# A change to a kernel

A Trainium2 kernel in raw Bass. Each change is traced through the code before it is run; then its result is given, and at the end why.

## The inputs

From the reference program:

~~~python
D_MODEL = 2048
BATCH = 1
SEQ = 256
DEPTH = 1
DEC_BATCH = 8
DEC_SEQ = 4
PAST_LEN = 1024
PAGE_SIZE = 128
HEAD_DIM = 128
A_GROUPS = ((128, 1), (512, 4), (2048, 16))
A_HPG = 2
A_HEADS = A_HPG * len(A_GROUPS)
A_QBLK = 128
B_HEADS = 4
B_BLOCK = 256
B_TOPK = 3
B_QBLK = 128
C_CHUNK = 128
C_GROUPS = 4
C_GROUP_DIM = 128
C_WIDTH = C_GROUPS * C_GROUP_DIM
D_WINDOWS = (2, 4, 8, 16)
D_GROUP_DIM = 128
D_WIDTH = len(D_WINDOWS) * D_GROUP_DIM
D_STATE = max(D_WINDOWS) - 1
D_FF = 5632
CONV_W = 3
REL_BUCKETS = 32
REL_MAX_EXACT = 16
REL_MAX_DIST = 2048
N_BIAS_HEADS = A_HEADS + B_HEADS
N_BRANCH = 4
EPS = 1e-6
NEG = -1e30
A_W = A_HEADS * HEAD_DIM
A_OUT = A_HPG * HEAD_DIM
B_W = B_HEADS * HEAD_DIM
OFF_AQ = 0
OFF_AK = OFF_AQ + A_W
OFF_AV = OFF_AK + A_W
OFF_BQ = OFF_AV + A_W
OFF_BK = OFF_BQ + B_W
OFF_BV = OFF_BK + B_W
OFF_C = OFF_BV + B_W
OFF_D = OFF_C + 2 * C_WIDTH
OFF_G = OFF_D + D_WIDTH
N_IN = OFF_G + N_BRANCH * D_MODEL
~~~

The reference program's inputs, by name, type and shape:

~~~text
x_prompt: float32 [1, 256, 2048]
x_sample: float32 [8, 4, 2048]
cache_win0: float32 [1, 8, 128, 2, 2, 128]
cache_win1: float32 [1, 8, 512, 2, 2, 128]
cache_win2: float32 [1, 8, 1024, 2, 2, 128]
cache_k: float32 [1, 80, 128, 4, 128]
cache_v: float32 [1, 80, 128, 4, 128]
page_table: int32 [8, 8]
state_pool: float32 [1, 8, 15, 512]
state_conv: float32 [1, 8, 2, 11264]
rel_bias_table: float32 [32, 10]
norm_mix_pre: float32 [1, 2048]
w_in: float32 [1, 2048, 13568]
c_ln_g: float32 [1, 512]
c_ws: float32 [1, 4, 128, 128]
c_bs: float32 [1, 4, 128]
d_w: float32 [1, 4, 128, 128]
d_scale: float32 [1, 512]
p_a: float32 [1, 256, 2048]
p_b: float32 [1, 512, 2048]
p_c: float32 [1, 512, 2048]
p_d: float32 [1, 512, 2048]
w_o: float32 [1, 2048, 2048]
norm_mix_post: float32 [1, 2048]
norm_ffn_pre: float32 [1, 2048]
w_up: float32 [1, 2048, 11264]
conv_w: float32 [1, 3, 11264]
conv_b: float32 [1, 11264]
w_down: float32 [1, 5632, 2048]
norm_ffn_post: float32 [1, 2048]
~~~

## The kernel

This version passes the check below. Parts that the changes do not touch are left out, as marked.

~~~python
from contextlib import ExitStack
import numpy as np
import concourse.bass as bass
from concourse import mybir
F32 = mybir.dt.float32
F32R = mybir.dt.float32r
I32 = mybir.dt.int32
ALU = mybir.AluOpType
ACT = mybir.ActivationFunctionType
AX = mybir.AxisListType
P = 128
D_MODEL, KC = 2048, 16
# ... lines 13 to 16 left out
A_HEADS, B_HEADS, HPG = 6, 4, 2
N_HEADS = A_HEADS + B_HEADS
# ... lines 19 to 35 left out
SEG = 4
UNIT_COLS = 512
N_RAW, N_SPLIT = 4, 2
N_UROW = 6
# ... lines 40 to 51 left out
        self.sem, self.known, self.key = sem, known, key
        self.n, self.round = 0, None
    def step(self, name, by=1):
        self.n += by
        self.known[self.key, name] = (self.n, self.round)
        return by
# ... lines 58 to 63 left out
    def at(self, name, i=None, back=0):
        n, loop = self.known.get((self.key, name), (1, None))
        if loop is None:
            return n
        per = self.known.get((self.key, "per", loop), 0)
        n -= back * per
        assert n >= 0, (self.key, name)
        return n if i is None else i * per + n
# ... lines 72 to 108 left out
def build(nc, known, d, o, ctx):
# ... lines 110 to 112 left out
    CH = TOK * 4
    R_XN = base
    R_Z = R_XN + 2 * KC * CH
    R_RAW = R_Z + 49152
    R_SPLIT = R_RAW + N_RAW * 8192
    R_M = R_SPLIT + 2 * N_SPLIT * 8192
    R_VTOK = R_M + N_O * CH
    R_U = R_VTOK + 2 * 1280 * 4 + 256
    R_SMALL = R_M + 2 * KC * CH
# ... lines 122 to 129 left out
        at = small[0]
        small[0] += (n + 31) // 32 * 32
        return sb(name, shape, dt, at)
    xn_hi = sb("xn_hi", [P, KC, TOK], F32R, R_XN)
    xn_lo = sb("xn_lo", [P, KC, TOK], F32R, R_XN + KC * CH)
    Z = sb("Z", [P, N_MIX, TOK], F32, R_Z)
    w_raw = [sb(f"w_raw{s}", [P, SEG, UNIT_COLS], F32, R_RAW + 8192 * s) for s in range(N_RAW)]
    w_hi = [sb(f"w_hi{s}", [P, SEG, UNIT_COLS], F32R, R_SPLIT + 8192 * s) for s in range(N_SPLIT)]
    w_lo = [sb(f"w_lo{s}", [P, SEG, UNIT_COLS], F32R, R_SPLIT + 8192 * (N_SPLIT + s)) for s in range(N_SPLIT)]
    x_nat = sb("x_nat", [P, 3, D_MODEL], F32, R_Z)
    xw = sb("xw", [P, KC, TOK], F32, R_Z + 3 * D_MODEL * 4)
    sq_n = sb("sq_n", [P, 2, 4, 512], F32, R_SPLIT + 8192 * N_SPLIT)
    sq_s = sb("sq_s", [NS, D_MODEL], F32, R_SPLIT + 8192)
    oh_prompt = sb("oh_prompt", [33, 4, 384], F32, R_Z + 3 * D_MODEL * 4 + KC * CH)
    x_T = sb("x_T", [P, KC, TOK], F32, R_M)
    prow = sb("prow", [88, 4, P], F32, R_M + KC * CH)
    nrow = sb("nrow", [72, P], F32, R_M + KC * CH + 2048)
    tabx = sb("tabx", [33, N_HEADS, P], F32, R_M + KC * CH + 2560)
    urow = sb("urow", [P, N_UROW, 384], F32, R_U)
    U = sb("U", [P, N_HEADS, 256], F32, R_U)
# ... lines 150 to 184 left out
    M_hi = sb("M_hi", [P, KC, TOK], F32R, R_M)
    M_lo = sb("M_lo", [P, KC, TOK], F32R, R_M + KC * CH)
    m_T = sb("m_T", [P, KC, TOK], F32, R_Z)
    x1 = sb("x1", [P, KC, TOK], F32, R_Z + KC * CH)
    hist_c = sb("hist_c", [P, 2 * FC, 16], F32, R_Z + 2 * KC * CH)
    crow = sb("crow", [P, 11, P], F32, R_Z + 2 * KC * CH + 2 * FC * 64)
# ... lines 191 to 203 left out
    gains = keep("gains", [P, 72])
# ... lines 205 to 207 left out
    tab = keep("tab", [33, N_HEADS])
    tab2 = keep("tab2", [65, N_HEADS])
# ... lines 210 to 234 left out
    NORM = {"mix_pre": 0, "mix_post": 16, "ffn_pre": 32, "ffn_post": 48, "c_ln": 64, "d_scale": 68}
    ps = nc.alloc_psum_tensor("ps", [P, 8, 512], F32)
    u_dram = nc.dram_tensor("u_dram", [N_HEADS, P, 384], F32)
    x_dram = nc.dram_tensor("x_dram", [P, KC, TOK], F32)
# ... lines 239 to 243 left out
    act = Count(sem("act_done"), known, "act")
    dve = Count(sem("dve_done"), known, "dve")
    pool = Count(sem("pool_done"), known, "pool")
    landed = {k: sem(f"landed_{k}") for k in
              ["prow", "nrow", "tab", "tab2", "oh_prompt", "x", "u", "x_saved", "hist", "ws", "dw", "small", "pages",
               "oh_sample", "x_back", "crow"]}
    x_landed = [sem(f"x_landed{q}") for q in range(4)]
    u_stored = [sem(f"u_stored{s}") for s in range(N_UROW)]
# ... lines 252 to 259 left out
    hi_ready, lo_ready, unit_done = sem("hi_ready"), sem("lo_ready"), sem("unit_done")
# ... lines 261 to 280 left out
    for h in range(B_HEADS):
        for m in range(2):
            units.append(([(Q_B + h, K_B + h, A_HEADS + h, A_HEADS + h)], 2 + h, m))
# ... lines 284 to 293 left out
    def unit_no(u0, per, i, j):
        if isinstance(i, int):
            return u0 + per * i + j, (u0 + per * i + j) // N_RAW, j % N_RAW, j % N_SPLIT
        return i * per + (u0 + j), i * (per // N_RAW) + (u0 + j) // N_RAW, j % N_RAW, j % N_SPLIT
    def ffn_unit(i, j):
        if isinstance(i, int) and i == 0:
            return unit_no(U_FFN, 12, 0, j)
        return unit_no(U_FFN - 4, 12, i, j)
    @block.sync
    def _(sp):
        sp.dma_start(x_nat[0:NS, 2, :], d["x_sample"].rearrange("n t c -> (n t) c")).then_inc(landed["x"], 16)
# ... lines 305 to 308 left out
        for name, dst, src in (
                ("nrow", nrow[0:16, :], d["norm_mix_pre"][0].rearrange("(c p) -> c p", p=P)),
                ("nrow", nrow[16:32, :], d["norm_mix_post"][0].rearrange("(c p) -> c p", p=P)),
                ("nrow", nrow[32:48, :], d["norm_ffn_pre"][0].rearrange("(c p) -> c p", p=P)),
                ("nrow", nrow[48:64, :], d["norm_ffn_post"][0].rearrange("(c p) -> c p", p=P)),
                ("nrow", nrow[64:68, :], d["c_ln_g"][0].rearrange("(c p) -> c p", p=P)),
                ("nrow", nrow[68:72, :], d["d_scale"][0].rearrange("(c p) -> c p", p=P)),
                ("tab", tab[0:32, :], d["rel_bias_table"])):
            sp.dma_start(dst, src).then_inc(landed[name], 16)
        def load(no, src):
            u, _, slot, _ = no
            if not isinstance(u, int) or u >= N_RAW:
                need = u - (N_RAW - 1)
                if not isinstance(need, int):
                    need = sp.snap(sp.to_reg(need))
                    sp.wait_ge(landed["x"], 16)
                sp.wait_ge(lo_ready, need)
            sp.dma_start(w_raw[slot][:, 0:src.shape[1], 0:src.shape[2]], src).then_inc(w_landed[slot], 16)
        def rows(w, r0, k, c0, n=UNIT_COLS):
            return w[bass.ds(r0, k * P), bass.ds(c0, n)].rearrange("(k p) c -> p k c", p=P)
        w_in, w_up, w_down = d["w_in"][0], d["w_up"][0], d["w_down"][0]
        def mix_group(i, h, g):
            for j in range(4):
                load(unit_no(4, 8, i, 4 * h + j), rows(w_in, j * 512, SEG, g * UNIT_COLS))
        for j in range(4):
            load(unit_no(0, 8, 0, j), rows(w_in, j * 512, SEG, 0))
        for name, dst, src in (
# ... lines 336 to 339 left out
                ("oh_prompt", oh_prompt[:, :, :], d["c_prompt"].rearrange("b (g i) -> b g i", g=4)),
# ... lines 341 to 346 left out
            sp.dma_start(dst, src).then_inc(landed[name], 16)
# ... lines 348 to 350 left out
        for s in range(N_UROW):
            sp.wait_ge(u_stored[s], 16 * len(range(s, N_HEADS, N_UROW)))
        sp.dma_start(U[:, :, :], bass.AP(u_dram.ap().tensor, P - 1, [[383, P], [P * 384, N_HEADS], [1, 256]]))\
            .then_inc(landed["u"], 16)
        for j in range(4):
            load(unit_no(36, 8, 0, j), rows(w_in, j * 512, SEG, 9 * UNIT_COLS))
        for j in range(4):
            load(unit_no(40, 8, 0, j), rows(w_in, j * 512, SEG, 10 * UNIT_COLS, 256))
# ... lines 359 to 361 left out
        for m in range(2):
            sp.wait_ge(act.sem, act.at(("k_tok", m)))
            sp.wait_ge(dve.sem, dve.at(("v_tok", m)))
            for g in range(3):
                if g == 0 and m == 0:
                    continue
# ... lines 368 to 393 left out
        for row, dst, n in ((0, 0, 32), (0, 32, 32), (32, 64, 1)):
            sp.dma_start(oh_sample[dst:dst + n, :], d["c_sample"][row:row + n, :]).then_inc(landed["oh_sample"], 16)
# ... lines 396 to 405 left out
        def value_loads(n, half):
            if half:
                sp.wait_ge(pe.sem, pe.at(("pv_b0", n)))
            elif n:
# ... lines 410 to 423 left out
        def gate_load(v):
            if v < N_GATE:
                i, b, j = v // 16, v // 4 % 4, v % 4
                load(unit_no(U_MIX, 16, 0, v), rows(w_in, j * 512, SEG, i * UNIT_COLS + (OFF_G + b * D_MODEL)))
            elif v < N_GATE + N_PROJ:
                i, b = (v - N_GATE) // 4, v % 4
                load(unit_no(U_MIX, 16, 0, v), rows(d["p_" + "abcd"[b]][0], 0, P_CHUNKS[b], i * UNIT_COLS))
# ... lines 431 to 434 left out
        sp.wait_ge(pe.sem, pe.at(("S", NA - 1)))
        sp.wait_ge(dve.sem, dve.at(("oc", 2)))
        sp.wait_ge(pool.sem, pool.at("z_own"))
        sp.wait_ge(landed["pages"], 16)
# ... lines 439 to 473 left out
        with sp.Fori(0, 2) as i:
            for g in range(2):
                for j in range(4):
                    load(unit_no(U_GATE, 8, i, 4 * g + j), rows(d["w_o"][0], j * 512, SEG, i * 1024 + g * UNIT_COLS))
        def up(i):
            for v in range(2):
                for j in range(4):
                    load(ffn_unit(i, 4 * v + j), rows(w_up, j * 512, SEG, i * UNIT_COLS + v * D_FF))
        def down(i):
            for j in range(4):
                load(ffn_unit(i, 8 + j if not (isinstance(i, int) and i == 11) else j),
                     rows(w_down, i * 512 - 512, SEG, j * UNIT_COLS))
# ... lines 486 to 510 left out
    def _(e):
# ... lines 512 to 553 left out
        e.wait_ge(landed["oh_sample"], 48)
# ... lines 555 to 576 left out
        e.dma_start(x1[:, :, :], x_dram.ap()).then_inc(landed["x_back"], 16)
        for c in range(8):
            rows_in = d["state_conv"][0].rearrange("n t c -> (n t) c")
            e.dma_start(crow[16 * c:16 * c + 16, :, :],
                        bass.AP(rows_in.tensor, rows_in.offset + c * P, [[2 * D_FF, 16], [8 * P, 11], [1, P]]))\
                .then_inc(landed["crow"], 16)
        e.wait_ge(landed["x_back"], 16)
# ... lines 584 to 608 left out
    def _(e):
        def hi(no, k=SEG, n=UNIT_COLS):
            u, r, slot, s = no
            e.wait_ge(w_landed[slot], r * 16 + 16)
            if not isinstance(u, int) or u >= N_SPLIT:
                e.wait_ge(unit_done, u - 1)
            e.activation(w_hi[s][:, 0:k, 0:n], w_raw[slot][:, 0:k, 0:n], ACT.Copy).then_inc(hi_ready, 1)
        def squares(tag, src, sq, q, ready):
            for s, v in ready:
                e.wait_ge(s, v)
            e.activation(sq[:, q], src[:, 4 * q:4 * q + 4, :], ACT.Square).then_inc(act.sem, act.step((tag, "sq", q)))
        def norm_hi(c, n):
            e.wait_ge(dve.sem, dve.at(("mix_pre", "w", c + n - 1)))
            e.activation(xn_hi[:, c:c + n, :], xw[:, c:c + n, :], ACT.Copy).then_inc(act.sem, act.step(("mix_pre", "hi", c)))
        e.wait_ge(pool.sem, pool.at("col1"))
        e.activation(col[0:1, 15:16], ones[0:1, 0:1], ACT.Sqrt).then_inc(act.sem, act.step("first_root"))
# ... lines 625 to 644 stand in the diff
        for c, n in FIRST[3:5]:
            norm_hi(c, n)
        def bias_rows(h0, h1):
            for h in range(h0, h1):
# ... lines 649 to 655 stand in the diff
                e.dma_start(u_dram.ap()[h], urow[:, h % N_UROW, :]).then_inc(u_stored[h % N_UROW], 16)
        def z_out(g, side, n, done):
            e.wait_ge(unit_done, done)
            e.activation(Z[:, bass.ds(g * 4, n), :], ps[:, 4 * side:4 * side + n, 0:TOK], ACT.Copy).then_inc(z_copied, 1)
# ... lines 660 to 677 stand in the diff
        e.wait_ge(unit_done, U_MIX)
        e.dma_start(ws_nat[:, :, :], d["c_ws"][0].rearrange("g t s -> t g s")).then_inc(landed["ws"], 16)
        e.wait_ge(lo_ready, U_MIX)
        e.dma_start(dw[:, :, :], d["d_w"][0].rearrange("g c e -> c g e")).then_inc(landed["dw"], 16)
        e.dma_start(hist_rows[:, :], d["state_pool"][0].rearrange("n j c -> (n j) c")).then_inc(landed["hist"], 16)
        e.wait_ge(z_copied, 11)
        e.activation(Z[:, U_C:X_D, :], Z[:, U_C:X_D, :], ACT.Gelu_apprx_tanh).then_inc(act.sem, act.step("gelu"))
        for m in range(3):
            n = P if m < 2 else NS
            e.wait_ge(pe.sem, pe.at(("tok", 2 * m)))
            e.activation(k_tok[0:n, m, :], view(ps, n, 0, [[1, 1280]]), ACT.Copy)\
                .then_inc(act.sem, act.step(("k_tok", m)))
        e.wait_ge(dve.sem, dve.at("xc"))
        e.activation(sq_c[:, :, :], vn[:, :, :], ACT.Square).then_inc(act.sem, act.step("xc_sq"))
        e.wait_ge(dve.sem, dve.at("c_var"))
        e.activation(stat[:, 1, :], stat[:, 0, :], ACT.Sqrt).then_inc(act.sem, act.step("c_sd"))
        e.wait_ge(pe.sem, pe.at("ws_T"))
        e.activation(ws_T[:, :, :], view(ps, P, 6 * 512, [[P, 4], [1, P]]), ACT.Copy)\
            .then_inc(act.sem, act.step("ws_T"))
        e.wait_ge(pe.sem, pe.at("xdT"))
        e.activation(xd_rows[0:HIST, 0, :], ps[0:HIST, 7, :], ACT.Copy).then_inc(act.sem, act.step("xd_prompt"))
        e.activation(xd_rows[:, 1, :], ps[0:NS, 3, :], ACT.Copy).then_inc(act.sem, act.step("xd_own"))
        e.wait_ge(landed["x_saved"], 16)
        def scaled_d(c):
            e.wait_ge(pe.sem, pe.at(("dy", c)))
            e.activation(O[:, 10 + c, :], ps[:, 5 - c % 2, 0:TOK], ACT.Identity,
                         scale=gains[:, NORM["d_scale"] + c:NORM["d_scale"] + c + 1])\
                .then_inc(act.sem, act.step(("od", c)))
        def prompt_out(k):
            groups, oc, m = units[k]
            e.wait_ge(pe.sem, pe.at(("PV", k)))
            e.activation(O[:, oc, m * P:m * P + P], ps[:, value_bank(k), 384:512], ACT.Copy)\
                .then_inc(act.sem, act.step(("O", k)))
        def exponentials(k):
            _, lp, c, _ = room(k)
            n = len(units[k][0]) * (units[k][2] + 1) * P
            e.wait_ge(dve.sem, dve.at(("nm", k)))
            e.activation(view(Lp, P, lp, [[1, n]]), view(Lp, P, lp, [[1, n]]), ACT.Exp, bias=col[:, c:c + 1],
                         accum_out=col[:, 3 + c:4 + c]).then_inc(act.sem, act.step(("E", k)))
        exponentials(0)
        for k, (groups, oc, m) in enumerate(units):
            _, lp, _, at = room(k)
            n = len(groups) * (m + 1) * P
            if k:
                prompt_out(k - 1)
            if k >= NA - 1 and k + 1 < NU:
                exponentials(k + 1)
            e.wait_ge(pe.sem, pe.at(("PT", k)))
            e.activation(view(PTp, P, lp, [[1, n]]), view(ps, P, at, [[1, n]]), ACT.Copy)\
# ... lines 727 to 735 stand in the diff
        def gate_hi(v):
            if v < N_GATE + N_PROJ:
                hi(unit_no(U_MIX, 16, 0, v), k=SEG if v < N_GATE else P_CHUNKS[v % 4])
            elif v < N_GATE + N_PROJ + 2:
                hi(unit_no(U_GATE, 8, 0, v - N_GATE - N_PROJ))
        def sigmoid(g):
            e.wait_ge(unit_done, U_MIX + 4 * g + 4)
            if g:
                e.wait_ge(sig_saved, 16 * g)
            e.activation(sig[:, :, :], ps[:, 4:8, 0:TOK], ACT.Sigmoid).then_inc(sig_ready, 1)
        def even_keys(n, q):
            e.wait_ge(keys_turned, 8 * n + q + 1)
            e.activation(kt_b[:, q % 4, :], ps[:, 0, :], ACT.Copy).then_inc(keys_even, 1)
        def probs_b(n):
            e.wait_ge(pe.sem, pe.at(("ptb", n)))
            e.activation(pt_b[:, 0:8, :, 0:NT], view(ps, P, 2 * 512, [[16, 8], [NT, B_HEADS], [1, NT]]), ACT.Copy)\
                .then_inc(act.sem, act.step(("pt_b0", n)))
            e.activation(pt_b[0:NS, 8, :, 0:NT], view(ps, NS, 2 * 512 + P, [[NT, B_HEADS], [1, NT]]), ACT.Copy)\
# ... lines 754 to 772 left out
        def near_keys(n):
            e.wait_ge(pe.sem, pe.at(("kTa", 0, n)))
            e.activation(kt_1[:, 0, :], ps[:, 0, :], ACT.Copy).then_inc(act.sem, act.step(("kt_a", 0, n)))
        def far_keys(n):
            e.wait_ge(pe.sem, pe.at(("kTa", 2, n)))
            e.activation(kt_2[:, :, :, :], view(ps, P, 0, [[256, HPG], [P, 2], [1, P]]), ACT.Copy)\
                .then_inc(act.sem, act.step(("kt_a", 2, n)))
        gate_hi(0)
        for k in range(2):
            e.wait_ge(pe.sem, pe.at(("bias_b", k)))
            e.activation(bias_b[:, 512 * k:512 * k + 512], ps[:, 4 + k, :], ACT.Copy)\
# ... lines 784 to 786 left out
        for v in range(N_GATE):
# ... lines 788 to 791 left out
            if v == N_GATE - 2:
                e.wait_ge(dve.sem, dve.at(("o", NB - 1)))
                for h in range(2):
                    e.activation(O_hi[:, 7 * h:7 * h + 7, :], O[:, 7 * h:7 * h + 7, :], ACT.Copy)\
# ... lines 796 to 821 left out
        for p in range(N_PROJ):
            gate_hi(N_GATE + p + 2)
            if p % 4 == 3:
                e.wait_ge(merged_f, p // 4 + 1)
                e.activation(M_hi[:, p - 3:p + 1, :], acc[:, :, :], ACT.Copy).then_inc(merged_hi, 1)
# ... lines 827 to 833 left out
        def high_chunks(c0, c1):
            for c in range(c0, c1):
                g = NORM["ffn_pre"] + c
                e.wait_ge(dve.sem, dve.at(("x1", max(a for a, _ in CHUNKS if a <= c))))
                e.activation(xn_hi[:, c, :], x1[:, c, :], ACT.Identity, scale=gains[:, g:g + 1])\
                    .then_inc(act.sem, act.step(("ffn_pre", "hi", c)))
# ... lines 840 to 845 left out
        for n in range(2, 17):
            hi(unit_no(U_GATE, 8, 0, n))
            if n % 4 == 1:
                g = n // 4 - 1
                out_squares(g)
                for c in range(4):
                    k = NORM["mix_post"] + 4 * g + c
                    e.activation(m_T[:, 4 * g + c, :], ps[:, 4 * (g % 2) + c, 0:TOK], ACT.Identity,
                                 scale=gains[:, k:k + 1]).then_inc(m_copied, 1)
        out_squares(3)
        hi(ffn_unit(0, 1))
        col_root("mix_post")
        e.wait_ge(pe.sem, pe.at("histc"))
        e.activation(view(hist_c, P, 0, [[1, 1408]]), view(ps, P, 0, [[1, 1408]]), ACT.Copy)\
            .then_inc(act.sem, act.step("hist_c"))
        high_chunks(0, 8)
        hi(ffn_unit(0, 2))
        high_chunks(8, 12)
        hi(ffn_unit(0, 3))
        high_chunks(12, 16)
        def act_high(i):
            e.wait_ge(act_f, i)
            e.activation(act_hi[:, :, 0:NP_TOK], hc[0][:, :, 0:NP_TOK], ACT.Copy).then_inc(act_hi_ready, 1)
            e.activation(view(act_hi, P, NP_TOK, [[TOK, 4], [NT, NB], [1, NT]]),
                         view(hc[0], P, HS, [[HW, 4], [NT + 2, NB], [1, NT]]), ACT.Copy).then_inc(act_hi_ready, 1)
# ... lines 871 to 881 left out
        def ffn_round(i):
            down = not isinstance(i, int) or i > 0
            early = isinstance(i, int) and i < 2
            if not early:
                hi(ffn_unit(i, 0))
                hi(ffn_unit(i, 1))
            window_copy(i, 0)
            if early and down:
                hi(ffn_unit(i, 2))
            if down:
                act_high(i)
            for j in range((3 if down else 4) if early else 2, 6):
                hi(ffn_unit(i, j))
# ... lines 895 to 899 left out
            hi(ffn_unit(i, 6))
            if not down:
                col_root("ffn_pre")
            hi(ffn_unit(i, 7))
            if not down:
                e.wait_ge(pe.sem, pe.at(("ffn_pre", "rstd")))
                e.activation(view(stat, P, 2 * TOK, [[144, 2], [1, 144]]), view(ps, P, 288, [[512, 2], [1, 144]]), ACT.Copy)\
                    .then_inc(act.sem, act.step(("ffn_pre", "rstd")))
            window_copy(i, 3)
            for j in (8, 9):
                hi(ffn_unit(i, j) if down else ffn_unit(1, j - 8))
# ... lines 911 to 913 left out
            if down:
                hi(ffn_unit(i, 10))
                window_copy(i, 6)
                hi(ffn_unit(i, 11))
# ... lines 918 to 921 left out
        hi(ffn_unit(11, 0))
        e.wait_ge(unit_done, ffn_unit(11, 0)[0])
        act_high(11)
        hi(ffn_unit(11, 1))
        hi(ffn_unit(11, 2))
        hi(ffn_unit(11, 3))
# ... lines 928 to 932 left out
        e.activation(tail_rows[:, 0:12, :], view(ps, 7 * TAIL, 0, [[P, 12], [1, P]]), ACT.Copy)\
            .then_inc(act.sem, act.step("tail_rows0"))
        e.activation(tail_rows[0:4 * TAIL, 12, :], ps[0:4 * TAIL, 3, 0:P], ACT.Copy)\
            .then_inc(act.sem, act.step("tail_rows"))
        col_root("ffn_post")
        for m in range(3):
            n = P if m < 2 else NS
            e.wait_ge(pe.sem, pe.at(("yT", m)))
            b = 4 * (m % 2)
            e.activation(y_nat[0:n, m, 0:1024], view(ps, n, b * 512, [[1, 1024]]), ACT.Copy)\
                .then_inc(act.sem, act.step(("y", m)))
    @block.vector
    def _(e):
        def lo(no, k=SEG, n=UNIT_COLS):
            u, _, slot, s = no
            e.wait_ge(hi_ready, u + 1)
            e.tensor_tensor(w_lo[s][:, 0:k, 0:n], w_raw[slot][:, 0:k, 0:n], w_hi[s][:, 0:k, 0:n].bitcast(F32),
                            ALU.subtract).then_inc(lo_ready, 1)
        def scaled(c, n):
            for k in range(c, c + n):
                e.scalar_tensor_tensor(out=xw[:, k, :], in0=x_T[:, k, :], scalar=gains[:, k:k + 1],
                                       in1=ps[:, 7, 0:TOK], op0=ALU.mult, op1=ALU.mult)\
                    .then_inc(dve.sem, dve.step(("mix_pre", "w", k)))
        def norm_lo(c, n):
# ... lines 957 to 967 stand in the diff
        e.wait_ge(dve.sem, dve.at("x_ss"))
        e.tensor_scalar(col[:, 9:11], col[:, 12:14], 1.0 / D_MODEL, EPS, ALU.mult, ALU.add)\
# ... lines 970 to 975 stand in the diff
        e.tensor_tensor(view(stat, P, TOK, [[P, 2], [1, P]]), view(ident, P, 0, [[0, 2], [1, P]]),
# ... lines 977 to 990 stand in the diff
        norm_lo(2, 2)
        scaled(4, 4)
        lo(unit_no(0, 8, 0, 1))
        norm_lo(4, 4)
        e.wait_ge(landed["tab"], 16)
        e.wait_ge(pool.sem, pool.at("tab_neg"))
        e.tensor_copy(tabx[:, :, :], view(tab, 33, 0, [[1, N_HEADS], [0, P]])).then_inc(dve.sem, dve.step("tabx"))
        scaled(8, 4)
        norm_lo(8, 4)
        e.wait_ge(pe.sem, pe.at("prowT"))
        e.tensor_copy(conv[:, :, :], view(ps, P, 5 * 512, [[88, 4], [1, 88]])).then_inc(dve.sem, dve.step("conv"))
        scaled(12, 4)
        lo(unit_no(0, 8, 0, 2))
        norm_lo(12, 4)
        lo(unit_no(0, 8, 0, 3))
        e.wait_ge(landed["tab2"], 32)
        e.wait_ge(pool.sem, pool.at("tab_a0"))
        for rows in (slice(0, 32), slice(64, 65)):
            e.tensor_copy(tab_a[rows, :, 0:HPG], tab2[rows, 0:A_HEADS].rearrange("b (g h) -> b g h", h=HPG))\
                .then_inc(dve.sem, dve.step("tab_a"))
        e.wait_ge(pool.sem, pool.at("tab_b0"))
        e.tensor_copy(view(tab_b, 65, 0, [[32, B_HEADS], [P + 1, NT]]), view(tab2, 65, A_HEADS, [[1, B_HEADS], [0, NT]]))\
# ... lines 1013 to 1018 left out
        with e.Fori(0, 4) as i:
            for j in range(8):
                lo(unit_no(4, 8, i, j))
        for j in range(4):
            lo(unit_no(36, 8, 0, j))
        for j in range(4):
            lo(unit_no(40, 8, 0, j), n=256)
# ... lines 1026 to 1029 left out
        e.wait_ge(landed["x_saved"], 16)
# ... lines 1031 to 1043 left out
        def c_norm():
            e.wait_ge(act.sem, act.at("c_sd"))
            e.reciprocal(stat[:, 2, :], stat[:, 1, :]).then_inc(dve.sem, dve.step("c_rstd"))
            e.wait_ge(dve.sem, dve.at("c_rstd"))
            for c in range(4):
                g = NORM["c_ln"] + c
                e.scalar_tensor_tensor(out=vn[:, c, :], in0=vn[:, c, :], scalar=gains[:, g:g + 1], in1=stat[:, 2, :],
                                       op0=ALU.mult, op1=ALU.mult).then_inc(dve.sem, dve.step(("vn", c)))
# ... lines 1052 to 1067 left out
            e.tensor_tensor(O[:, 6:10, t0:t0 + n], view(ps, P, (4 + m % 2) * 512, [[n, 4], [1, n]]),
                            Z[:, U_C:V_C, t0:t0 + n], ALU.mult).then_inc(dve.sem, dve.step(("oc", m)))
        def d_pooled():
            e.wait_ge(pool.sem, pool.at("s16"))
            sums = [xe_b, xe_a, xe_b, xe_a]
            for c in range(4):
                e.tensor_tensor(sums[c][:, c, HIST:HIST + 15], sums[c][:, c, HIST:HIST + 15],
                                ramp[:, 16 * c:16 * c + 15], ALU.mult).then_inc(dve.sem, dve.step(("ramp", c)))
            e.wait_ge(dve.sem, dve.at(("ramp", 3)))
            for c in range(4):
                e.scalar_tensor_tensor(out=pooled[:, c, 0:NP_TOK], in0=sums[c][:, c, HIST:XS], scalar=1.0 / D_WIN[c],
                                       in1=Z[:, X_D + c, 0:NP_TOK], op0=ALU.mult, op1=ALU.subtract)\
                    .then_inc(dve.sem, dve.step(("pooled0", c)))
                e.scalar_tensor_tensor(out=view(pooled, P, c * TOK + NP_TOK, [[NT, NB], [1, NT]]),
                                       in0=view(sums[c], P, c * XE + XS + HIST, [[HIST + NT, NB], [1, NT]]),
                                       scalar=1.0 / D_WIN[c],
                                       in1=view(Z, P, (X_D + c) * TOK + NP_TOK, [[NT, NB], [1, NT]]),
# ... lines 1085 to 1099 stand in the diff
            groups, oc, m = units[k]
            bank, lp, c, _ = room(k)
            ng, nk, h0 = len(groups), (m + 1) * P, groups[0][3]
            n = ng * nk
            e.wait_ge(pe.sem, pe.at(("S", k)))
            if k >= 2:
                e.wait_ge(pe.sem, pe.at(("PT", k - 2 if k < NA else max(NA - 2, k - 3))))
            e.scalar_tensor_tensor(out=view(Lp, P, lp, [[nk, ng], [1, nk]]),
                                   in0=view(ps, P, 512 * bank, [[256, ng], [1, nk]]), scalar=SCALE,
                                   in1=view(U, P, h0 * 256 + 256 - nk, [[512, ng], [1, nk]]),
                                   op0=ALU.mult, op1=ALU.add).then_inc(dve.sem, dve.step(("L", k)))
            e.wait_ge(dve.sem, dve.at(("L", k)))
            e.tensor_reduce(col[:, c:c + 1], view(Lp, P, lp, [[1, n]]), AX.X, ALU.max, negate=True)\
                .then_inc(dve.sem, dve.step(("nm", k)))
        def normalise(k):
            groups, oc, m = units[k]
            _, lp, c, _ = room(k)
            n = len(groups) * (m + 1) * P
            e.wait_ge(act.sem, act.at(("E", k)))
            e.reciprocal(col[:, 6 + c:7 + c], col[:, 3 + c:4 + c]).then_inc(dve.sem, dve.step(("rs", k)))
            e.wait_ge(dve.sem, dve.at(("rs", k)))
            e.tensor_scalar(view(Lp, P, lp, [[1, n]]), view(Lp, P, lp, [[1, n]]), col[:, 6 + c:7 + c], None, ALU.mult)\
# ... lines 1122 to 1128 stand in the diff
                logits(j)
            beside(k)
        def gate_lo(v):
            if v < N_GATE + N_PROJ:
                lo(unit_no(U_MIX, 16, 0, v), k=SEG if v < N_GATE else P_CHUNKS[v % 4])
            elif v < N_GATE + N_PROJ + 2:
                lo(unit_no(U_GATE, 8, 0, v - N_GATE - N_PROJ))
        e.wait_ge(pe.sem, pe.at("bias_own"))
        for g in range(3):
            e.tensor_copy(view(bias_a, P, 320 + 32 * g, [[96, NB], [1, NS]]),
                          view(ps, P, (6 * 512, 6 * 512 + 256, 7 * 512)[g], [[NS, NB], [1, NS]]))\
                .then_inc(dve.sem, dve.step(("bias_own", g)))
        e.tensor_copy(bias_b[:, PAST:PAST + NB * NS], ps[:, 7, 256:512]).then_inc(dve.sem, dve.step("bias_own_b"))
        gate_lo(0)
        e.wait_ge(pe.sem, pe.at("bias"))
        e.tensor_copy(bias_a[:, 0:320], ps[:, 2, 0:320]).then_inc(dve.sem, dve.step("bias_past"))
        e.tensor_copy(v_own_a[:, :], ps[0:96, 3, 0:256]).then_inc(dve.sem, dve.step("bias"))
# ... lines 1146 to 1297 left out
        def low_chunks(c0, c1):
            for c in range(c0, c1):
                g = NORM["ffn_pre"] + c
                e.wait_ge(act.sem, act.at(("ffn_pre", "hi", c)))
                e.scalar_tensor_tensor(out=xn_lo[:, c, :], in0=x1[:, c, :], scalar=gains[:, g:g + 1],
                                       in1=xn_hi[:, c, :].bitcast(F32), op0=ALU.mult, op1=ALU.subtract)\
                    .then_inc(dve.sem, dve.step(("ffn_pre", "lo", c)))
        for j in range(2, 17):
            lo(unit_no(U_GATE, 8, 0, j))
# ... lines 1307 to 1313 left out
        for c in range(4):
            k = NORM["mix_post"] + 12 + c
            e.tensor_scalar(m_T[:, 12 + c, :], ps[:, 4 + c, 0:TOK], gains[:, k:k + 1], None, ALU.mult)\
                .then_inc(m_copied, 1)
        lo(ffn_unit(0, 1))
# ... lines 1319 to 1321 left out
        e.wait_ge(landed["x_back"], 16)
# ... lines 1323 to 1330 left out
        lo(ffn_unit(0, 2))
# ... lines 1332 to 1334 left out
        lo(ffn_unit(0, 3))
# ... lines 1336 to 1382 left out
        def ffn_round(i):
            fixed = isinstance(i, int)
            down, before = not fixed or i > 0, not fixed or i > 1
            if before:
                y_add(i - 1, 2, ffn_unit(i - 1, 10))
                lo(ffn_unit(i, 0))
                y_add(i - 1, 3, ffn_unit(i - 1, 11))
                lo(ffn_unit(i, 1))
            if fixed and down:
                lo(ffn_unit(i, 2))
            if down:
                product(i)
            if not fixed:
                lo(ffn_unit(i, 2))
# ... lines 1397 to 1399 left out
            for j in range(3 if down else 4, 7):
                lo(ffn_unit(i, j))
# ... lines 1402 to 1407 left out
            if not down:
                col_variance("ffn_pre", 2, 288)
                col_rstd("ffn_pre")
                lo(ffn_unit(i, 7))
            h_out(i, 0, u0 + 4)
            conv_pair(i, 0, 0)
            if down:
                lo(ffn_unit(i, 7))
            conv_pair(i, 0, 2)
            if not down:
                lo(ffn_unit(1, 0))
                lo(ffn_unit(1, 1))
            if down:
                lo(ffn_unit(i, 8))
                lo(ffn_unit(i, 9))
            h_out(i, 1, u0 + 8)
            if down:
                y_add(i, 0, ffn_unit(i, 8))
                lo(ffn_unit(i, 10))
            conv_pair(i, 1, 0)
            if down:
                y_add(i, 1, ffn_unit(i, 9))
                lo(ffn_unit(i, 11))
# ... lines 1431 to 1435 left out
        lo(ffn_unit(11, 0))
# ... lines 1437 to 1440 left out
        lo(ffn_unit(11, 1))
        y_add(11, 0, ffn_unit(11, 0))
        lo(ffn_unit(11, 2))
        y_add(11, 1, ffn_unit(11, 1))
        lo(ffn_unit(11, 3))
# ... lines 1446 to 1455 left out
        for q in range(4):
            for c in range(4 * q, 4 * q + 4):
                g = NORM["ffn_post"] + c
                e.scalar_tensor_tensor(out=m_T[:, c, :], in0=m_T[:, c, :], scalar=gains[:, g:g + 1],
# ... lines 1460 to 1472 left out
    def _(e):
        def turn(dst, src, n):
            return e.transpose(dst, src, ident[0:n, 0:n])
# ... lines 1476 to 1480 left out
            return mm
        def unit(no, x_hi, x_lo, k0, side, first, last, k=SEG, n=4, fresh=None):
            u, _, _, s = no
            e.wait_ge(lo_ready, u + 1)
            for r in range(k):
                if fresh == "ffn_pre" or fresh and any(a == k0 + r for a, _ in FIRST):
                    e.wait_ge(dve.sem, dve.at((fresh, "lo", k0 + r)))
                for c in range(n):
                    dst = ps[:, 4 * side + c, 0:TOK]
                    cols = slice(c * P, c * P + P)
                    e.matmul(dst, w_hi[s][:, r, cols], x_hi[:, k0 + r, :], start=first and r == 0, stop=False)
                    e.matmul(dst, w_hi[s][:, r, cols], x_lo[:, k0 + r, :], start=False, stop=False)
                    mm = e.matmul(dst, w_lo[s][:, r, cols], x_hi[:, k0 + r, :], start=False,
                                  stop=last and r == k - 1)
            mm.then_inc(unit_done, 1)
        def keep_busy(bank, n):
# ... lines 1497 to 1508 stand in the diff
                e.wait_ge(k.sem, k.at(("x_T", c - 4)))
            for m in range(3):
                n = P if m < 2 else NS
                mm = turn(ps[:, c % 4, m * P:m * P + n], x_nat[0:n, m, c * P:c * P + P], n)
# ... lines 1513 to 1529 stand in the diff
        for j in range(4):
            unit(unit_no(0, 8, 0, j), xn_hi, xn_lo, 4 * j, 0, j == 0, j == 3, fresh="mix_pre")
            if j == 0:
                e.wait_ge(landed["prow"], 32)
                for r in range(4):
                    mm = turn(ps[:, 5, 88 * r:88 * r + 88], prow[:, r, :], 88)
                mm.then_inc(pe.sem, pe.step("prowT"))
                e.wait_ge(landed["oh_prompt"], 16)
# ... lines 1538 to 1546 stand in the diff
                e.wait_ge(z_copied, i * 2 + h)
                group([unit_no(4, 8, i, 4 * h + j) for j in range(4)], 1 - h)
        e.wait_ge(z_copied, 8)
        group([unit_no(36, 8, 0, j) for j in range(4)], 1)
        e.wait_ge(z_copied, 9)
        group([unit_no(40, 8, 0, j) for j in range(4)], 0, n=2)
        e.wait_ge(z_copied, 11)
        e.wait_ge(act.sem, act.at("gelu"))
        for k in range(4):
            mm = e.matmul(ps[:, 6, 0:TOK], ones[:, :], Z[:, V_C + k, :], start=k == 0, stop=k == 3)
        mm.then_inc(pe.sem, pe.step("vsum"))
        for r in range(6):
            m, v = r // 2, r % 2
            n = P if m < 2 else NS
            if r >= 2:
                k, name = (dve, "v_tok") if v else (act, "k_tok")
                e.wait_ge(k.sem, k.at((name, m - 1)))
            chunks = [(V_A if v else K_A) + c for c in range(6)] + [(V_B if v else K_B) + c for c in range(4)]
            for c, chunk in enumerate(chunks):
                mm = turn(view(ps, n, 1536 * v + P * c, [[1, P]]), Z[:, chunk, m * P:m * P + n], P)
# ... lines 1567 to 1571 left out
        e.wait_ge(landed["ws"], 16)
        for g in range(4):
            mm = turn(ps[:, 6, g * P:g * P + P], ws_nat[:, g, :], P)
# ... lines 1575 to 1577 left out
        for c in range(4):
            turn(ps[0:HIST, 7, c * P:c * P + P], Z[:, X_D + c, NP_TOK - HIST:NP_TOK], P)
            mm = turn(ps[0:NS, 3, c * P:c * P + P], Z[:, X_D + c, NP_TOK:TOK], P)
        mm.then_inc(pe.sem, pe.step("xdT"))
        e.wait_ge(landed["hist"], 16)
        e.wait_ge(act.sem, act.at("ws_T"))
        for c in range(4):
            mm = turn(ps[:, 6, 120 * c:120 * c + 120], hist_rows[:, c * P:c * P + P], 120)
        mm.then_inc(pe.sem, pe.step("histT"))
        def c_turned(m):
# ... lines 1588 to 1591 left out
            for c in range(4):
                mm = turn(ps[0:n, 4 + m % 2, c * P:c * P + P], vn[:, c, m * P:m * P + n], P)
            mm.then_inc(pe.sem, pe.step(("vnT", m)))
        def c_spread():
            e.wait_ge(landed["small"], 16 * 5)
# ... lines 1597 to 1604 left out
            else:
                e.wait_ge(dve.sem, dve.at(("bs_own", 3) if m else ("vc", 2)))
            bias = view(bs, 1, 0, [[1, 512]]) if m < 2 else view(bs_own, 1, 0, [[1, 128]])
            bank = 4 + m % 2
            e.matmul(ps[:, bank, 0:4 * n], ones[0:1, :], bias, start=True, stop=False, skip_group_check=True)
            for g in range(4):
                w = ws_T[:, g, :] if m < 2 else view(wd, NS, g * NS, [[1, NS]])
                mm = e.matmul(ps[:, bank, g * n:g * n + n], vc_tok[0:n, m, g * P:g * P + P], w,
                              start=False, stop=g == 3, skip_group_check=True)
            mm.then_inc(pe.sem, pe.step(("mix", m)))
        def d_product(c):
            if c == 0:
                e.wait_ge(landed["dw"], 16)
                e.wait_ge(dve.sem, dve.at(("oc", 2)))
            e.wait_ge(dve.sem, dve.at(("pooled", c)))
            if c >= 2:
                e.wait_ge(act.sem, act.at(("od", c - 2)))
# ... lines 1622 to 1641 stand in the diff
                e.wait_ge(act.sem, act.at("xd_own"))
            if k >= 2:
                e.wait_ge(act.sem, act.at(("O", k - 2 if k < NA else max(NA - 2, k - 4))))
            for g, (qc, kc, _, _) in enumerate(groups):
                mm = e.matmul(view(ps, P, 512 * room(k)[0] + 256 * g, [[1, (m + 1) * P]]), Z[:, qc, m * P:m * P + P],
                              Z[:, kc, 0:(m + 1) * P], start=True, stop=True)
            mm.then_inc(pe.sem, pe.step(("S", k)))
        e.wait_ge(act.sem, act.at(("k_tok", 2)))
        logits(0)
        for k, (groups, oc, m) in enumerate(units):
            bank, lp, _, at = room(k)
            for j in range(ahead(k - 1) + 1 if k else 1, ahead(k) + 1):
                logits(j)
            blocks = [(g, b) for g in range(len(groups)) for b in range(m + 1)]
            beside(k)
            if k == 0:
# ... lines 1658 to 1661 left out
            for n, _ in enumerate(blocks):
                mm = turn(view(ps, P, at + n * P, [[1, P]]), view(Lp, P, lp + n * P, [[1, P]]), P)
# ... lines 1664 to 1692 left out
        for h in range(HPG):
            mm = turn(ps[0:96, 3, h * P:h * P + P], view(z_own, P, (V_A + 3 * h) * NS, [[1, 96]]), P)
# ... lines 1695 to 1697 left out
        def turn_keys(n, q):
# ... lines 1699 to 1703 left out
            elif n:
                k = dve if q % 2 else act
                e.wait_ge(k.sem, k.at(("kt_a", q + 2, n - 1)))
            for r in range(4):
                mm = turn(ps[:, q % 2, r * P:r * P + P], k_half[:, r, h * P:h * P + P], P)
# ... lines 1709 to 1786 left out
        def near_keys(n):
            e.wait_ge(win_landed[1], 64 * n + 64)
            for h in range(HPG):
                e.wait_ge(keys_odd if h else keys_even, 4 * n + 4)
                for r in range(4):
                    mm = turn(ps[:, h, r * P:r * P + P], w1[:, r, h * P:h * P + P], P)
# ... lines 1793 to 1802 left out
        def far_keys(n):
            e.wait_ge(win_landed[2], 64 * n + 64)
            e.wait_ge(act.sem, act.at(("kt_a", 0, n)))
            for h in range(HPG):
                for b in range(2):
                    mm = turn(ps[:, 0, (2 * h + b) * P:(2 * h + b) * P + P], w2[:, b, h * P:h * P + P], P)
# ... lines 1809 to 1811 left out
            for h in range(HPG):
                mm = turn(ps[:, 1, h * P:h * P + P], w0[:, h * P:h * P + P], P)
# ... lines 1814 to 1824 left out
        for v in range(N_GATE):
# ... lines 1826 to 1829 left out
            unit(unit_no(U_MIX, 16, 0, v), xn_hi, xn_lo, 4 * (v % 4), 1, v % 4 == 0, v % 4 == 3)
# ... lines 1831 to 1871 left out
        for p in range(N_PROJ):
# ... lines 1873 to 1877 left out
            unit(unit_no(U_MIX, 16, 0, N_GATE + p), O_hi, O_lo, O_CHUNK[b], p % 2, True, True, k=P_CHUNKS[b])
        with e.Fori(0, 2) as i:
            for g in range(2):
                e.wait_ge(m_copied, i * (4 + 4 * g))
                e.wait_ge(p_used, 15 + g)
                for j in range(4):
                    if g == 0 and j % 3 == 0:
                        e.wait_ge(merged_lo, 4 if j else 3)
                    unit(unit_no(U_GATE, 8, i, 4 * g + j), M_hi, M_lo, 4 * j, g, j == 0, j == 3)
        e.wait_ge(m_copied, 12)
        e.wait_ge(landed["crow"], 16 * 8)
        for k in range(11):
            mm = turn(view(ps, P, k * P, [[1, P]]), crow[:, k, :], P)
# ... lines 1891 to 1896 left out
        keep_busy(6, 8)
# ... lines 1898 to 1900 left out
        keep_busy(6, 8)
# ... lines 1902 to 1937 left out
        for k in range(13):
            n = 7 * TAIL if k < 12 else 4 * TAIL
            mm = turn(view(ps, n, k * P, [[1, P]]), view(tails, P, k * 7 * TAIL, [[1, n]]), P)
# ... lines 1941 to 1946 left out
        keep_busy(5, 6)
# ... lines 1948 to 1950 left out
        keep_busy(5, 16)
        e.wait_ge(act.sem, act.at("tail_rows"))
        for m in range(3):
            n = P if m < 2 else NS
            b = 4 * (m % 2)
            if m == 1:
                e.wait_ge(dve.sem, dve.at(("ffn_post", "w", KC - 1)))
# ... lines 1958 to 1960 left out
            for c in range(KC):
# ... lines 1962 to 1964 left out
                mm = turn(view(ps, n, b * 512 + c * P, [[1, P]]), m_T[:, c, m * P:m * P + n], P)
# ... lines 1966 to 1989 left out
~~~

## The check

Each version is built for the chip and then run in the instruction-level simulator with its race detector on. The run must end, and the outputs must be finite and agree with the reference within bounds. A version can fail by a data race, a semaphore race, a deadlock, NaN or inf, wrong values, a read of memory that it has not written, or a refusal by the build. The simulator fills memory that was never written with NaN and refuses most reads of bytes that still belong to an earlier tile.

## Change 1, to the kernel above

~~~diff
--- before.py
+++ after.py
@@ -625,20 +625,28 @@
         e.wait_ge(landed["x"], 16)
         e.activation(sq_s[:, :], x_nat[0:NS, 2, :], ACT.Square, accum_out=col[0:NS, 8:9])\
             .then_inc(act.sem, act.step(("x_sq", 2)))
-        for q in range(4):
+        def row_squares(q):
             e.wait_ge(x_landed[q], 16)
             for m in range(2):
                 e.activation(sq_n[:, m, q, :], x_nat[:, m, 512 * q:512 * q + 512], ACT.Square,
                              accum_out=col[:, 4 * m + q:4 * m + q + 1]).then_inc(act.sem, act.step(("x_sq", m)))
-            c = 4 * q + 3
+        def turned(c):
             e.wait_ge(pe.sem, pe.at(("xT", c)))
             e.activation(x_T[:, c, :], ps[:, 3, 0:TOK], ACT.Copy).then_inc(act.sem, act.step(("x_T", c)))
+        row_squares(0)
+        turned(3)
+        row_squares(1)
+        row_squares(2)
+        turned(7)
+        row_squares(3)
+        hi(unit_no(0, 8, 0, 0))
+        turned(11)
         e.wait_ge(dve.sem, dve.at("x_var"))
         e.activation(col[:, 12:15], col[:, 9:12], ACT.Sqrt).then_inc(act.sem, act.step("x_sd"))
+        turned(15)
         e.wait_ge(dve.sem, dve.at(("x_T", KC - 2)))
         e.wait_ge(act.sem, act.at(("x_T", KC - 1)))
         e.dma_start(x_dram.ap(), x_T[:, :, :]).then_inc(landed["x_saved"], 16)
-        hi(unit_no(0, 8, 0, 0))
         for c, n in FIRST[0:3]:
             norm_hi(c, n)
         hi(unit_no(0, 8, 0, 1))
@@ -649,7 +657,7 @@
                 e.wait_ge(pe.sem, pe.at(("urow", h)))
                 if h >= N_UROW:
                     e.wait_ge(u_stored[h % N_UROW], 16 * (h // N_UROW))
-                e.activation(urow[:, h % N_UROW, :], ps[:, 4 + h % 3, 0:384], ACT.Copy)\
+                e.activation(urow[:, h % N_UROW, :], ps[:, 4 + h % 4, 0:384], ACT.Copy)\
                     .then_inc(act.sem, act.step(("urow", h)))
             for h in range(h0, h1):
                 e.wait_ge(act.sem, act.at(("urow", h)))
@@ -660,18 +668,19 @@
         hi(unit_no(0, 8, 0, 2))
         norm_hi(*FIRST[5])
         hi(unit_no(0, 8, 0, 3))
-        bias_rows(0, 5)
-        bias_rows(5, 7)
-        bias_rows(7, N_HEADS)
+        bias_rows(0, 3)
+        bias_rows(3, 6)
+        hi(unit_no(4, 8, 0, 0))
+        bias_rows(6, N_HEADS)
         with e.Fori(0, 4) as i:
-            for h in range(2):
-                for j in range(4):
-                    hi(unit_no(4, 8, i, 4 * h + j))
-                    if j == 1:
-                        z_out(i * 2 + h, h, 4, i * 8 + (4 + 4 * h))
+            for j in range(1, 9):
+                hi(unit_no(4, 8, i, j))
+                if j % 4 == 1:
+                    z_out(i * 2 + j // 4, j // 4, 4, i * 8 + (4 + 4 * (j // 4)))
         for g in range(2):
             for j in range(4):
-                hi(unit_no(36 + 4 * g, 8, 0, j), n=256 if g else UNIT_COLS)
+                if g or j:
+                    hi(unit_no(36 + 4 * g, 8, 0, j), n=256 if g else UNIT_COLS)
                 if j == 1:
                     z_out(8 + g, g, 4, 36 + 4 * g)
         z_out(10, 0, 2, U_MIX)
@@ -727,9 +736,9 @@
                 .then_inc(act.sem, act.step(("pt", k)))
             if k < NA - 1:
                 exponentials(k + 1)
-            if k in (5, 6):
-                scaled_d(2 * k - 10)
-                scaled_d(2 * k - 9)
+            if k in (6, 7):
+                scaled_d(2 * k - 12)
+                scaled_d(2 * k - 11)
         prompt_out(NU - 1)
         e.wait_ge(dve.sem, dve.at(("P", NU - 1)))
         e.wait_ge(stored, n_stored[1])
@@ -957,11 +966,13 @@
             e.wait_ge(act.sem, act.at(("mix_pre", "hi", c)))
             e.tensor_tensor(xn_lo[:, c:c + n, :], xw[:, c:c + n, :], xn_hi[:, c:c + n, :].bitcast(F32), ALU.subtract)\
                 .then_inc(dve.sem, dve.step(("mix_pre", "lo", c)))
-        for c in range(KC):
-            if c % 4 == 3:
-                continue
+        def turned(c):
             e.wait_ge(pe.sem, pe.at(("xT", c)))
             e.tensor_copy(x_T[:, c, :], ps[:, c % 4, 0:TOK]).then_inc(dve.sem, dve.step(("x_T", c)))
+        for c in (0, 1, 2, 4, 5, 6, 8, 9, 10):
+            turned(c)
+        lo(unit_no(0, 8, 0, 0))
+        turned(12)
         e.wait_ge(act.sem, act.at(("x_sq", 1)))
         e.tensor_reduce(col[:, 12:14], view(col, P, 0, [[4, 2], [1, 4]]), AX.X, ALU.add)\
             .then_inc(dve.sem, dve.step("x_ss"))
@@ -970,6 +981,10 @@
             .then_inc(dve.sem, dve.step("x_var0"))
         e.tensor_scalar(col[:, 11:12], col[:, 8:9], 1.0 / D_MODEL, EPS, ALU.mult, ALU.add)\
             .then_inc(dve.sem, dve.step("x_var"))
+        e.wait_ge(pe.sem, pe.at("nrowT"))
+        e.tensor_copy(gains[:, :], ps[:, 6, 0:72]).then_inc(dve.sem, dve.step("gains"))
+        turned(13)
+        turned(14)
         e.wait_ge(act.sem, act.at("x_sd"))
         e.reciprocal(col[:, 6:9], col[:, 12:15]).then_inc(dve.sem, dve.step("x_rs"))
         e.wait_ge(dve.sem, dve.at("x_rs"))
@@ -977,14 +992,11 @@
                         view(col, P, 6, [[1, 2], [0, P]]), ALU.mult).then_inc(dve.sem, dve.step("x_diag0"))
         e.tensor_scalar(stat[:, 1, NP_TOK:TOK], ident[:, 0:NS], col[:, 8:9], None, ALU.mult)\
             .then_inc(dve.sem, dve.step("x_diag"))
-        e.wait_ge(pe.sem, pe.at("nrowT"))
-        e.tensor_copy(gains[:, :], ps[:, 6, 0:72]).then_inc(dve.sem, dve.step("gains"))
         e.wait_ge(dve.sem, dve.at("gains"))
         e.wait_ge(act.sem, act.at(("x_T", KC - 1)))
         e.wait_ge(pe.sem, pe.at("x_rstd"))
         scaled(0, 1)
         scaled(1, 1)
-        lo(unit_no(0, 8, 0, 0))
         norm_lo(0, 1)
         norm_lo(1, 1)
         scaled(2, 2)
@@ -1085,15 +1097,17 @@
                                        op0=ALU.mult, op1=ALU.subtract).then_inc(dve.sem, dve.step(("pooled", c)))
         def beside(k):
             if k == 0:
+                c_norm()
+            if k == 1:
                 c_tokens(0)
                 c_tokens(1)
-            if k == 1:
+            if k == 2:
                 c_tokens(2)
                 c_own()
-            if k == 2:
+            if k == 3:
                 c_gated(0)
                 c_gated(1)
-            if k == 3:
+            if k == 4:
                 c_gated(2)
                 d_pooled()
         def logits(k):
@@ -1122,7 +1136,6 @@
                 .then_inc(dve.sem, dve.step(("P", k)))
         e.wait_ge(landed["u"], 16)
         logits(0)
-        c_norm()
         for k in range(NU):
             normalise(k)
             for j in range(ahead(k - 1) + 1 if k else 1, ahead(k) + 1):
@@ -1497,12 +1510,12 @@
             for _ in range(n):
                 e.matmul(ps[:, bank, 0:P], ones[:, :], ident[:, :], start=True, stop=True)
         e.wait_ge(pool.sem, pool.at("ident"))
-        keep_busy(6, 8)
         e.wait_ge(landed["x"], 16)
         for c in range(KC):
             if c % 4 == 0:
-                if c:
-                    keep_busy(6, 2)
+                if c == 12:
+                    e.wait_ge(landed["nrow"], 16 * 6)
+                    turn(ps[:, 6, 0:72], nrow[:, :], 72).then_inc(pe.sem, pe.step("nrowT"))
                 e.wait_ge(x_landed[c // 4], 16)
             if c >= 4:
                 k = act if c % 4 == 3 else dve
@@ -1513,17 +1526,16 @@
             mm.then_inc(pe.sem, pe.step(("xT", c)))
         def bias_rows(h0, h1):
             for h in range(h0, h1):
-                if h >= 3:
-                    e.wait_ge(act.sem, act.at(("urow", h - 3)))
-                e.matmul(ps[:, 4 + h % 3, 0:384], tabx[:, h, :], oh_prompt[:, h // 2 if h < A_HEADS else 3, :],
+                if h >= 4:
+                    e.wait_ge(act.sem, act.at(("urow", h - 4)))
+                elif h == 3:
+                    e.wait_ge(dve.sem, dve.at(("mix_pre", "w", KC - 1)))
+                e.matmul(ps[:, 4 + h % 4, 0:384], tabx[:, h, :], oh_prompt[:, h // 2 if h < A_HEADS else 3, :],
                          start=True, stop=True).then_inc(pe.sem, pe.step(("urow", h)))
-        e.wait_ge(landed["nrow"], 16 * 6)
-        turn(ps[:, 6, 0:72], nrow[:, :], 72).then_inc(pe.sem, pe.step("nrowT"))
-        keep_busy(5, 4)
         e.wait_ge(dve.sem, dve.at("x_diag"))
         e.matmul(ps[:, 7, 0:TOK], ones[:, :], stat[:, 1, :], start=True, stop=True)\
             .then_inc(pe.sem, pe.step("x_rstd"))
-        keep_busy(5, 10)
+        keep_busy(5, 4)
         def group(nos, side, n=4):
             for j, no in enumerate(nos):
                 unit(no, xn_hi, xn_lo, 4 * j, side, j == 0, j == 3, n=n)
@@ -1538,9 +1550,11 @@
             elif j == 1:
                 e.wait_ge(dve.sem, dve.at("tabx"))
                 e.wait_ge(dve.sem, dve.at("conv"))
-                bias_rows(0, 5)
+                bias_rows(0, 3)
             elif j == 2:
-                bias_rows(5, N_HEADS)
+                bias_rows(3, 6)
+            else:
+                bias_rows(6, N_HEADS)
         e.wait_ge(act.sem, act.at(("urow", N_HEADS - 1)))
         with e.Fori(0, 4) as i:
             for h in range(2):
@@ -1622,20 +1636,20 @@
             e.matmul(ps[:, 5 - c % 2, 0:TOK], dw[:, c, :], pooled[:, c, :], start=True, stop=True)\
                 .then_inc(pe.sem, pe.step(("dy", c)))
         def beside(k):
-            if k == 0:
+            if k == 1:
                 c_turned(0)
                 c_turned(1)
-            if k == 1:
+            if k == 2:
                 c_turned(2)
                 c_spread()
-            if k == 2:
+            if k == 3:
                 c_mixed(0)
                 c_mixed(1)
-            if k == 3:
+            if k == 4:
                 c_mixed(2)
-            if k in (5, 6):
-                d_product(2 * k - 10)
-                d_product(2 * k - 9)
+            if k in (6, 7):
+                d_product(2 * k - 12)
+                d_product(2 * k - 11)
         def logits(k):
             groups, oc, m = units[k]
             if k == 1:
~~~

### Trace

1. Hunks in order.
- ScalarE start: `row_squares(q)`/`turned(c)` split out; `hi(unit_no(0,...))` moves before `turned(11)`; `turned(15)` goes behind `x_sd`. Touches `sq_n`, bank 3, `w_hi[0]`, `hi_ready`.
- ScalarE `bias_rows`: bank `4 + h % 3` becomes `4 + h % 4`.
- ScalarE mix loop: bias groups are 0-3, 3-6, 6-10; `hi` of unit 4 is hoisted; the loop runs j = 1..8; unit 36 is dropped from the tail.
- ScalarE `scaled_d`: k in (6, 7).
- VectorE start: `lo` of unit 0 moves before `turned(12)`; `gains` moves earlier; 13 and 14 follow it.
- VectorE `beside`: shifted by one, `c_norm` at k = 0.
- TensorE start: `keep_busy` calls cut, `nrowT` moves into c == 12; bias banks, groups and waits change.
- TensorE `beside`: shifted by one; d products at 6, 7.

2. Start-up cycle across three engines. ScalarE order: squares 0, x_T 3, squares 1 and 2, x_T 7, squares 3, hi 0, x_T 11, wait `x_var`, `x_sd`, x_T 15. VectorE order: x_T 0..10 without 3 and 7, lo 0, x_T 12, wait `("x_sq", 1)`, `x_ss`, `x_var`, `gains`, 13, 14, wait `x_sd`. TensorE: xT c waits for x_T c-4. Could `x_var` wait for something behind it? It needs x_T 12, hence xT 12, hence x_T 8 and, in order, xT 11, which waits x_T 7: all earlier. Then xT 13, 14, 15 wait x_T 9, 10, 11; x_T 11 precedes the ScalarE wait for `x_var`. hi 0 needs only `w_landed[0]`, whose load has no `lo_ready` wait because u < 4. The printed order has no cycle.

3. Memory of the early split. `sq_s` starts at R_SPLIT + 8192, which is `w_hi[1]`; hi 0 writes `w_hi[0]` at R_SPLIT. No overlap. `sq_n` is 2·4·512·4 = 16384 bytes at R_SPLIT + 16384, which is `w_lo[0]` and `w_lo[1]`. lo 0 writes `w_lo[0]`, over `sq_n[:, 0]`, and now runs before the wait for `("x_sq", 1)`. Is that ordered? It waits `hi_ready` >= 1, given by hi 0, issued after `row_squares(3)` on ScalarE. The Trainium skill describes the ScalarE queue as strict FIFO, and an increment attached to an engine instruction fires on its completion. So the squares precede lo 0 if completion also follows queue order; this rests on a weaker base than the former count. lo 1 comes after `x_sq` 1, so `w_lo[1]` is covered by the count.

4. Same-engine reads on VectorE. `scaled` reads x_T 12..14 and `gains`. The wait for `gains` used to follow every x_T; it now precedes 13 and 14 in the count. The line `e.wait_ge(dve.sem, dve.at("x_rs"))` stands between and has a higher count than x_T 14. Covered. The ScalarE store to `x_dram` waits for dve x_T 14 and its own x_T 15, so all chunks are complete.

5. `nrowT`. It waits for 16·6, six `nrow` loads are printed, and it writes bank 6 while the transposes use banks 0-3. The gains copy waits `nrowT`. Bank 6 is next written by h = 2, after the waits for `tabx` and `conv`, both later in the count than `gains`. Bank 5: `keep_busy(5, 4)`, then `prowT`, read by `conv`, awaited before h = 1. The removed busy calls carry no increments.

6. Unit 0 writes banks 0-3. The last reads there are dve x_T 14 and act x_T 15. Unit 0 waits for `("mix_pre", "lo", 0)`, behind VectorE's wait for `("x_T", KC - 1)`. Closed.

7. Four bias banks. h = 0,1,2 use 4,5,6; h = 3 uses 7, which holds `x_rstd` for `scaled`. The branch `elif h == 3` waits for `("mix_pre", "w", KC - 1)`, the last reader. h = 4 waits urow 0 and reuses bank 4; h = 7 waits urow 3; h = 9 waits urow 5. Reader and writer use the same formula. The next user of banks 4-7 is the group of unit 4, behind the wait for urow 9.

8. Progress of bias groups. TensorE: unit 1, h 0-2, unit 2, h 3-5, unit 3, h 6-9. ScalarE: hi 2, hi 3 (waits `unit_done` 2), urow 0-2, 3-5, hi 4, urow 6-9. TensorE h = 4 needs urow 0, which follows hi 3: met, as unit 1 is done. VectorE runs `scaled(12, 4)` before lo 2, so h = 3 can pass. hi 4 needs `unit_done` 3, given by unit 2 before h 3. Urow slots: h = 6 needs `u_stored[0]` 16, issued after group 0-3; h = 9 needs slot 3, stored after group 3-6. No circle.

9. hi 4 itself waits `w_landed[0]` 32. Its load needs `lo_ready` 1. The sp lines with the main mix loads are left out, but they stand before the printed `u_stored` waits, since unit 36 is what follows them. The slot `w_hi[0]` was last read by unit 2, counted in the 3.

10. Rotated loop. For i = 0, j = 1..8 gives units 5..12; i = 1 gives 13..20; i = 3 gives 29..36. At j = 8, `unit_no` returns u = 8i + 12, round 2i + 3, slot 0, split 0. i = 3: unit 36, round 9, equal to 36 // 4. Tail: g = 0 does 37, 38, 39, g = 1 does 40-43, so every unit occurs once. `z_out`: j = 1 gives (2i, side 0, 8i + 4); j = 5 gives (2i + 1, side 1, 8i + 8), as before. Unit 36 keeps 512 columns.

11. Does hi 36 inside the loop block? Its load stands behind sp's waits for `u_stored`; every urow store is issued before the ScalarE loop. hi 36 needs `unit_done` 35, i.e. units through 34, whose group needs z_copied 7, supplied at i = 3, j = 1. Closed.

12. `beside` shift. VectorE k = 0 ends with `c_norm`; TensorE `c_turned(0)` is at k = 1, `c_tokens(0)` at VectorE k = 1, `c_turned(2)` and `c_own` at k = 2, mixing and gating at 3 and 4. VectorE before `c_norm` needs only E 0 and logits through ahead(0), whose S products TensorE issues before any vn wait. `c_mixed(2)` needs `("bs_own", 3)` from k = 2 and earlier `oc`. `c_gated(2)` at VectorE k = 4 needs mix 2, issued before PT 4. No mutual wait appears.

13. D products: k = 6 gives c 0, 1; k = 7 gives 2, 3, on TensorE and ScalarE alike. `d_product(2)` waits od 0, done by ScalarE after PT 6, which TensorE issues in k = 6. `d_product(0)` waits `oc` 2, from VectorE k = 4. All four run before the loop's end.

14. Banks and lifetimes in the shift. C and D work uses banks 4 and 5. Lines defining `room` and `value_bank`, the banks of `c_spread`, and the addresses of `vn`, `pooled` and `Lp` are left out. D products already used 4 and 5 during B-head units 5 and 6, C work already used them during A-head units; nothing printed puts attention there at k = 4 or 7. This cannot be settled further.

15. Weighing. No certain fault was found. The riskiest new access is lo 0 over `sq_n[:, 0]`, closed by `e.wait_ge(hi_ready, u + 1)` together with ScalarE's FIFO order. Next comes bank 7 for h = 3, closed by the `("mix_pre", "w", KC - 1)` wait. Residual doubt lies in the unprinted bank map for the shifted C steps. The forecast is a pass.

Verdict before the run: it passes the check (chance of passing: 80 in 100).

### Result

The version passed the check. It also gave the right result on a Trainium2 chip.

## Why change 1 passed

A near version failed with a data race:

~~~text
RaceCondition: Single-core race (core 0)
WRITE(w_lo0_58) without proper synchronization with prior op WRITE(sq_n_62) which is Activation instruction #12, but this WRITE is only synchronized with Activation instructions through #11.
Prior Instruction I-3065 : ACT Activation wait:S[x_landed3]>=16 out=[dt.float32@sq_n_62_set+1536:[[4096, 128], [1, 512]], dt.float32@col_146_set+3:[[16, 128], [1, 1]]] in=[dt.float32@x_nat_60_set+1536:[[6144, 128], [1, 512]], 0, 1, 0] func=ActivationFunctionType.Square  update:S[act_done]++1
[cut]
~~~

From that version to this one:

~~~diff
--- before.py
+++ after.py
@@ -639,6 +639,6 @@
         row_squares(2)
         turned(7)
+        row_squares(3)
         hi(unit_no(0, 8, 0, 0))
-        row_squares(3)
         turned(11)
         e.wait_ge(dve.sem, dve.at("x_var"))
~~~

The tightest place is the early split of unit 0. `sq_n` is 16384 bytes from `R_SPLIT + 8192 * N_SPLIT`, so `sq_n[:, 0]` is exactly the 8192 bytes of `w_lo[0]`. VectorE now issues `lo(unit_no(0, 8, 0, 0))` before its wait for `("x_sq", 1)`. The only guard left is `e.wait_ge(hi_ready, u + 1)`, here 1.

That count covers only what stands on ScalarE up to `hi`. In the passing version `row_squares(3)` precedes `hi`, so all squares lie behind the increment. In the near version `hi` came first.

Counted from `first_root`, `hi` is Activation #11 and the m = 0 square of q = 3 is #12, the very pair in the message: `sq_n` at +1536 against `w_lo0`, "only synchronized with Activation instructions through #11". Swapping the two lines makes the increment cover that square.

The deciding rule is that an increment attached to a compute instruction covers that instruction and the earlier compute work of that in-order queue, never later work. The message shows the checker counting so; the Trainium skill's PSUM page gives ScalarE a strict FIFO queue and lets an attached increment fire on completion. Before the change, the wait for `("x_sq", 1)` protected `w_lo[0]`. The chip gave the right result for the passing version; the near version on a chip is not run.

The trace in hindsight. The forecast was right. Step 3 decided it: it found `w_lo[0]` over `sq_n[:, 0]` and closed it with `hi_ready` >= 1 behind `row_squares(3)`. Recounted: 2·4·512·4 = 16384 bytes, half of it 8192, one split slot. Step 3's doubt about a "weaker base" is settled for the checker by the message, which credits everything through #11. Step 14 rested on left-out lines for `room`, `value_bank` and `c_spread`; its words "during B-head units 5 and 6" depend on `NA`, which is not printed. Step 9 also placed left-out sp loads by inference. The pass shows no bank conflict in the shifted C and D steps, and the chip gave the right result.

To carry over. When a split or load into aliased scratch is moved ahead of the wait that guarded the old data, count on the producing engine which old accesses stand before the increment that is now waited for. Any that stand after it are unordered, unless another wait or a drain covers them.
